# Forward pass of a four-block hybrid sequence model over 256 tokens

A Trainium2 kernel in Tile, and a series of changes to it. Each change is traced through the code, then its result is given.

The kernel holds 256 tokens of width 2048 in `h` and takes them through a gated-recurrence block, an mLSTM block and two blocks with state-space mixing, attention, cross-attention and a feed-forward part. Each projection reads fp32 weights by DMA into tag `raw`, splits them into `F32R` high and low halves on ScalarE and VectorE, and sums three products in PSUM tiles of tag `acc`. Activations are transposed on TensorE by `to_features` and kept as pairs from `new_pair`, each tile of which takes one of the 25 slots of tag `u`. Dependencies between accesses of the same buffer are tracked, and `load` in addition calls `tc.keep_in_program_order` on its DMA. Slots of one tag go out in the order in which the code first writes the tiles.

## The inputs

The reference program's inputs, by name, type and shape:

~~~text
x: float32 [1, 256, 2048]
p: float32 [2, 1, 256, 256]
e_norm: float32 [1, 2048]
e_w_in: float32 [1, 2048, 6144]
a_lb_logits: float32 [2, 1024]
a_norm: float32 [1, 1024]
b_conv_w: float32 [1, 4, 1024]
b_conv_b: float32 [1, 1024]
b_w_r: float32 [1, 8, 128, 128]
b_b_r: float32 [1, 1024]
b_w_i: float32 [1, 8, 128, 128]
b_b_i: float32 [1, 1024]
b_lambda: float32 [1, 1024]
e_w_out: float32 [1, 2048, 2048]
o_norm: float32 [1, 2048]
o_w_in: float32 [1, 2048, 8208]
c_conv_w: float32 [1, 4, 2048]
c_conv_b: float32 [1, 2048]
c_b_i: float32 [1, 8]
c_b_f: float32 [1, 8]
c_norm: float32 [1, 2048]
o_w_out: float32 [1, 2048, 2048]
ple_w: float32 [2, 256, 2048]
ple_norm: float32 [2, 2048]
ple_gate_w: float32 [2, 2048, 2048]
final_norm: float32 [2048]
mem_2: float32 [1, 256, 2048]
positions_2: int32 [1, 256]
attn_norm_g_2: float32 [2, 2048]
w_in_2: float32 [2, 2048, 3664]
conv_w_2: float32 [2, 4, 1536]
conv_b_2: float32 [2, 1536]
dt_bias_2: float32 [2, 16]
a_log_2: float32 [2, 16]
d_skip_2: float32 [2, 16]
ssd_norm_g_2: float32 [2, 1024]
q_a_norm_g_2: float32 [2, 512]
w_q_b_2: float32 [2, 512, 1536]
kv_a_norm_g_2: float32 [2, 512]
w_kv_b_2: float32 [2, 512, 2048]
mla_q_norm_g_2: float32 [2, 192]
mla_k_norm_g_2: float32 [2, 192]
w_out_2: float32 [2, 2048, 2048]
xattn_norm_g_2: float32 [2, 2048]
mem_norm_g_2: float32 [2, 2048]
w_xq_2: float32 [2, 2048, 512]
w_xk_2: float32 [2, 2048, 512]
w_xv_2: float32 [2, 2048, 512]
xq_norm_g_2: float32 [2, 128]
xk_norm_g_2: float32 [2, 128]
w_xo_2: float32 [2, 512, 2048]
ffn_norm_g_2: float32 [2, 2048]
w_gate_2: float32 [2, 2048, 5632]
w_up_2: float32 [2, 2048, 5632]
w_down_2: float32 [2, 5632, 2048]
~~~

## The kernel

This version passes the check below. Parts that the changes do not touch are left out, as marked.

~~~python
from contextlib import ExitStack
import numpy as np
import concourse.bass as bass
from concourse import mybir
F32 = mybir.dt.float32
F32R = mybir.dt.float32r
I32 = mybir.dt.int32
U8 = mybir.dt.uint8
AF = mybir.ActivationFunctionType
ALU = mybir.AluOpType
AX = mybir.AxisListType
PSUM = bass.MemoryType.PSUM
T = 256
D = 2048
KT = 16
EPS = 1e-6
NEG = -1.0e30
ONCE = ("sp_z", "sp_a", "sp_l", "lg_s", "lg_s2", "lg_p", "dtr", "da", "fb", "nf", "lf", "le", "bcum", "ssk", "ssq", "ck",
        "cq", "cq_t", "ckn", "ckr", "ssl", "cl", "cl_t", "sskr", "ssm", "rm", "xks", "xkc", "xkc_t", "xqs", "xqc",
        "xqc_t", "ss2", "r2", "pos", "lmx", "nlam")
HGRN_LEVELS = (1, 2, 4, 8, 16, 32, 64)
TWO_PI = 6.283185307179586
TWO_PI_PARTS = (6.28125, 0.001934051513671875, 1.255422830581665e-06, 2.430840251310684e-10)
PI_IN = 3.1415925
ROUND = 12582912.0
C_IDENT, C_ONES, C_TRI, C_PBIG, C_AMASK, C_INVF = 0, 128, 256, 384, 512, 768
N_CST = 800
def _constants():
    c = np.zeros((128, N_CST), np.float32)
    i = np.arange(128)
    c[:, C_IDENT:C_IDENT + 128] = np.eye(128)
    c[:, C_ONES:C_ONES + 128] = 1.0
    valid = i[None, :] >= i[:, None]
    c[:, C_TRI:C_TRI + 128] = valid
    c[:, C_PBIG:C_PBIG + 128] = np.where(valid, 0.0, -NEG)
    c[:, C_AMASK + 128:C_AMASK + 256] = np.where(i[None, :] <= i[:, None], 0.0, NEG)
    invf = np.float32(1.0) / np.power(
        np.float32(10000.0), np.arange(0, 64, 2, dtype=np.float32) / np.float32(64)
    )
    c[:, C_INVF:C_INVF + 32] = invf[None, :]
    masks = np.zeros((128, len(HGRN_LEVELS) * 64 + 128), np.float32)
    for n, m in enumerate(HGRN_LEVELS):
        blk = np.repeat(np.arange(64 // m), m)
        masks[:, n * 64:(n + 1) * 64] = (i[:, None] // (2 * m) == blk[None, :]) & (i[:, None] % (2 * m) < m)
    masks[:, len(HGRN_LEVELS) * 64:] = np.eye(128)
    return c, masks
def _body(tc, a, cst, msk, out, probe=None):
    nc = tc.nc
    V, S, G, PE = nc.vector, nc.scalar, nc.gpsimd, nc.tensor
    with ExitStack() as ctx:
        def pool(name, bufs, **kw):
            return ctx.enter_context(tc.tile_pool(name=name, bufs=bufs, **kw))
        one = pool("one", 1)
        raw_p = pool("raw", 3)
        hl_p = pool("hl", 5)
        u_p = pool("u", 25)
        w_p = pool("w", 4)
        sm = pool("sm", 2)
        acc_p = pool("acc", 4, space=PSUM)
        tr_p = pool("tr", 2, space=PSUM)
        mx_p = pool("mx", 2, space=PSUM)
        def hp():
            return tc.high_priority(offset=4000)
        def unit(shape, dt=F32, name="u"):
            return u_p.tile(shape, dt, tag="u", name=name)
        def wtile(shape, name="w"):
            return w_p.tile(shape, F32, tag="w", name=name)
        def small(shape, name):
            p = one if name in ONCE else sm
            return p.tile(shape, F32, tag=name, name=name)
        def tr_tile(shape):
            return tr_p.tile(shape, F32, tag="tr", name="tr")
        def mx_tile(shape):
            return mx_p.tile(shape, F32, tag="mx", name="mx")
        mm = PE.matmul
        def load(dst, src):
            tc.keep_in_program_order(nc.sync.dma_start(dst, src))
        cc = one.tile([128, N_CST], F32, name="cc")
        mk = one.tile([128, len(HGRN_LEVELS) * 64 + 128], U8, name="mk")
        ident = cc[:, C_IDENT:C_IDENT + 128]
        ones = cc[:, C_ONES:C_ONES + 128]
        tri = cc[:, C_TRI:C_TRI + 128]
        mh = one.tile([128, 16], F32, name="mh")
        h = one.tile([128, 2, D], F32, name="h")
        vcols = one.tile([128, 120 + 128 * 3], F32, name="vcols")
        def first_loads(c):
            nc.sync.dma_start(
                h[:, :, c * 512:(c + 1) * 512],
                a["x"][0, :, c * 512:(c + 1) * 512].rearrange("(m p) n -> p m n", p=128),
            )
        def rows(name, l=None):
            ap = a[name] if l is None else a[name][l]
            if len(ap.shape) == 1:
                n = ap.shape[0] // 128
                return n, ap.rearrange("(r c) -> r c", c=128)
            if ap.shape[0] == 1:
                return ap.shape[1] // 128, ap[0].rearrange("(r c) -> r c", c=128)
            k, n = ap.shape
            return k * n // 128, ap.rearrange("k (r c) -> (k r) c", c=128)
        col = {}
        def load_cols(base, specs):
            stage = wtile([128, 128], "stage")
            r0 = 0
            for key, (n, ap) in specs:
                load(stage[r0:r0 + n, :], ap)
                col[key] = base + r0
                r0 += n
            ps = tr_tile([128, 128])
            PE.transpose(ps[:, :r0], stage[:r0, :], cc[:r0, C_IDENT:C_IDENT + r0])
            V.tensor_copy(vcols[:, base:base + r0], ps[:, :r0])
        def vc(key, i=0):
            j = col[key] + i
            return vcols[:, j:j + 1]
        with tc.high_priority(offset=1000000):
            first_loads(0)
            nc.sync.dma_start(cc[:, 0:256], cst[:, 0:256])
            load_cols(0, [("e_norm", rows("e_norm"))])
            for c in range(1, 4):
                first_loads(c)
            V.memset(mh, -0.5)
        def wload(w, k0, nk, n0, nn):
            with hp():
                raw = raw_p.tile([128, 4, 512], F32, tag="raw", name="raw")
                nc.sync.dma_start(
                    raw[:, :nk, :nn],
                    w[k0 * 128:(k0 + nk) * 128, n0:n0 + nn].rearrange("(k p) n -> p k n", p=128),
                )
                res = []
                for i in range(0, nk, 2):
                    e = min(i + 2, nk)
                    hi = hl_p.tile([128, 2, 512], F32R, tag="hi", name="whi")
                    lo = hl_p.tile([128, 2, 512], F32R, tag="lo", name="wlo")
                    S.activation(hi[:, :e - i, :nn], raw[:, i:e, :nn], AF.Copy)
                    V.tensor_tensor(
                        lo[:, :e - i, :nn], raw[:, i:e, :nn], hi[:, :e - i, :nn].bitcast(F32), ALU.subtract
                    )
                    res += [(k0 + i + j, hi[:, j, :], lo[:, j, :]) for j in range(e - i)]
            return res
        def groups(ks):
            res, i = [], 0
            while i < len(ks):
                j = i
                while j + 1 < len(ks) and ks[j + 1] == ks[j] + 1 and j + 1 - i < 4:
                    j += 1
                res.append((ks[i], j + 1 - i))
                i = j + 1
            return res
        def tokens_by_cols(xt, ks, w, n0, nn):
            ps = [acc_p.tile([128, 512], F32, tag="acc", name="acc") for _ in range(2)]
            i, last = 0, len(ks) - 1
            for k0, nk in groups(ks):
                for k, hi, lo in wload(w, k0, nk, n0, nn):
                    xh, xl = xt(k)
                    for m in range(2):
                        s = slice(m * 128, m * 128 + 128)
                        mm(ps[m][:, :nn], xh[:, s], hi[:, :nn], start=i == 0, stop=False)
                        mm(ps[m][:, :nn], xh[:, s], lo[:, :nn], start=False, stop=False)
                        mm(ps[m][:, :nn], xl[:, s], hi[:, :nn], start=False, stop=i == last)
                    i += 1
            return [p[:, :nn] for p in ps]
        def cols_by_tokens(xt, ks, w, n0):
            ps = [acc_p.tile([128, 512], F32, tag="acc", name="acc") for _ in range(4)]
# ... lines 163 to 177 left out
        def new_pair():
            return unit([128, 4, T], F32R, "thi"), unit([128, 4, T], F32R, "tlo")
        def reader(pairs, k_off=0):
            return lambda k: (pairs[(k - k_off) // 4][0][:, k % 4, :], pairs[(k - k_off) // 4][1][:, k % 4, :])
        def split(hi, lo, src, gain=None):
            if gain is None:
                S.activation(hi, src, AF.Copy)
                V.tensor_tensor(lo, src, hi.bitcast(F32), ALU.subtract)
            else:
                S.activation(hi, src, AF.Copy, scale=gain)
                V.scalar_tensor_tensor(lo, src, gain, hi.bitcast(F32), ALU.mult, ALU.subtract)
        def to_features(src, gain=None):
            hi, lo = new_pair()
            with hp():
                for b in range(2):
                    ps = tr_tile([128, 2, T])
                    for j in range(2):
                        for m in range(2):
                            PE.transpose(ps[:, j, m * 128:(m + 1) * 128], src(m, b * 2 + j), ident)
                    if gain is None:
                        split(hi[:, 2 * b:2 * b + 2, :], lo[:, 2 * b:2 * b + 2, :], ps)
                    else:
                        for j in range(2):
                            split(hi[:, 2 * b + j, :], lo[:, 2 * b + j, :], ps[:, j, :], gain(b * 2 + j))
            return hi, lo
        def h_tile(c):
            return lambda m, j: h[:, m, c * 512 + j * 128:c * 512 + (j + 1) * 128]
        junk = one.tile([128, 512], F32, name="junk")
        def sumsq(dst, src):
            n = 1
            for s in src.shape[1:]:
                n *= s
            S.activation(junk[:, :n], src, AF.Square, accum_out=dst)
        def rsqrt(dst, src, n, scale):
            tmp = small([128, 16], "rsq")
            V.tensor_scalar(tmp[:, :n], src, scale, EPS, ALU.mult, ALU.add)
            G.tensor_tensor(dst, tmp[:, :n], mh[:, :n], ALU.pow)
        def flat(ap):
            return ap.rearrange("p a b -> p (a b)")
        def row_scale(ss, n):
            ms = small([128, 2], "ms")
            r = small([128, 2], "r")
            V.tensor_reduce(ms, ss, AX.X, ALU.add)
            rsqrt(r, ms, 2, 1.0 / n)
            return r
        def broadcast_rows(r):
            rb = wtile([128, 2, 128], "rb")
            rbc = one.tile([128, T], F32, tag="rbc", name="rbc")
            for m in range(2):
                V.tensor_scalar(rb[:, m, :], ident, r[:, m:m + 1], None, ALU.mult)
            ps = tr_tile([128, T])
            mm(ps, ones, flat(rb), start=True, stop=True)
            V.tensor_copy(rbc, ps)
            return rbc
        def res_add(ps, c):
            with hp():
                for m in range(2):
                    hs = h[:, m, c * 512:(c + 1) * 512]
                    V.tensor_tensor(hs, ps[m], hs, ALU.add)
        def res_sumsq(ss, c):
            for m in range(2):
                sumsq(ss[:, m, c:c + 1], h[:, m, c * 512:(c + 1) * 512])
        def evac_rbc(ps, rbc, name):
            u = unit([128, 4, T], F32, name)
            with hp():
                for q in range(4):
                    V.tensor_tensor(u[:, q, :], ps[q], rbc, ALU.mult)
            return u
        def log1p(dst, z, shape):
            s = small(shape, "lg_s")
            s2 = small(shape, "lg_s2")
            p = small(shape, "lg_p")
            V.tensor_scalar(s, z, 2.0, None, ALU.add)
            V.reciprocal(s, s)
# ... lines 252 to 259 left out
            V.tensor_tensor(dst, p, s, ALU.mult)
        def exp_neg_abs(dst, y, shape):
            ab = small(shape, "sp_a")
            V.scalar_tensor_tensor(ab, y, -1.0, y, ALU.mult, ALU.max)
            S.activation(dst, ab, AF.Exp, scale=-1.0)
        def softplus(dst, y, shape):
            z = small(shape, "sp_z")
            exp_neg_abs(z, y, shape)
            lg = small(shape, "sp_l")
            log1p(lg, z, shape)
            V.scalar_tensor_tensor(dst, y, 0.0, lg, ALU.max, ALU.add)
        def conv_taps(x, bias, tap, ntile, rows_per_tap, t0, dst):
            for q in range(ntile):
                V.tensor_scalar(
                    dst[:, q, :], x[:, q, :], vc(tap, 3 * rows_per_tap + t0 + q), vc(bias, t0 + q), ALU.mult, ALU.add
                )
                for d in (1, 2, 3):
                    V.scalar_tensor_tensor(
                        dst[:, q, d:], x[:, q, :T - d], vc(tap, (3 - d) * rows_per_tap + t0 + q),
                        dst[:, q, d:], ALU.mult, ALU.add,
                    )
        def ple(i):
            pt = wtile([128, 2, T], "pt")
            load(pt, a["p"][i, 0].rearrange("(m p) n -> p m n", p=128))
            gb = [unit([128, 1024], F32, "pgain") for _ in range(2)]
            for j in range(2):
                load(gb[j], a["ple_norm"][i, j * 1024:(j + 1) * 1024].partition_broadcast(128))
            hl = unit([128, 2, 2, T], F32R, "pT")
            ps = tr_tile([128, 2, T])
            for j in range(2):
                for m in range(2):
                    PE.transpose(ps[:, j, m * 128:(m + 1) * 128], pt[:, m, j * 128:(j + 1) * 128], ident)
            split(hl[:, 0], hl[:, 1], ps)
            ss = small([128, 2, 4], "pss")
            pl = []
            for c in range(4):
                pp = tokens_by_cols(lambda k: (hl[:, 0, k, :], hl[:, 1, k, :]), [0, 1], a["ple_w"][i], c * 512, 512)
                u = unit([128, 2, 512], F32, "pl")
                for m in range(2):
                    with hp():
                        V.tensor_copy(u[:, m, :], pp[m])
                    sumsq(ss[:, m, c:c + 1], u[:, m, :])
                pl.append(u)
            r = row_scale(ss, D)
            for c in range(4):
                for m in range(2):
                    V.scalar_tensor_tensor(
                        pl[c][:, m, :], pl[c][:, m, :], r[:, m:m + 1],
                        gb[c // 2][:, (c % 2) * 512:(c % 2 + 1) * 512], ALU.mult, ALU.mult,
                    )
            return pl
        def ple_gate(i, pairs, pl, after):
            for c in range(4):
                ps = tokens_by_cols(reader(pairs), K16, a["ple_gate_w"][i], c * 512, 512)
                with hp():
                    for m in range(2):
                        sg = wtile([128, 512], "sg")
                        S.activation(sg, ps[m], AF.Sigmoid)
                        V.tensor_tensor(sg, sg, pl[c][:, m, :], ALU.mult)
                        hs = h[:, m, c * 512:(c + 1) * 512]
                        V.tensor_tensor(hs, sg, hs, ALU.add)
                after(c)
        def block2_cols(l):
            load_cols(248 + 128 * l, [
                (f"attn{l}", rows("attn_norm_g_2", l)), (f"scw{l}", rows("conv_w_2", l)),
                (f"scb{l}", rows("conv_b_2", l)), (f"ssd{l}", rows("ssd_norm_g_2", l)),
                (f"qa{l}", rows("q_a_norm_g_2", l)), (f"kva{l}", rows("kv_a_norm_g_2", l)),
                (f"xq{l}", rows("xq_norm_g_2", l)), (f"xk{l}", rows("xk_norm_g_2", l)),
                (f"mq{l}", (1, a["mla_q_norm_g_2"][l:l + 1, 0:128])),
                (f"mk{l}", (1, a["mla_k_norm_g_2"][l:l + 1, 0:128])),
                (f"xn{l}", rows("xattn_norm_g_2", l)), (f"mn{l}", rows("mem_norm_g_2", l)),
            ])
        ss = small([128, 2, 4], "ss")
        xp = []
        for c in range(4):
            xp.append(to_features(h_tile(c), lambda j, c=c: vc("e_norm", c * 4 + j)))
            res_sumsq(ss, c)
        r = row_scale(ss, D)
        rbc = broadcast_rows(r)
        xt = reader(xp)
        w_in = a["e_w_in"][0]
        load_cols(16, [
            ("lb", rows("a_lb_logits")), ("bcw", rows("b_conv_w", 0)),
            ("bcb", rows("b_conv_b")), ("bbr", rows("b_b_r")), ("bbi", rows("b_b_i")),
            ("lam", rows("b_lambda")), ("a_norm", rows("a_norm")), ("o_norm", rows("o_norm")),
        ])
        load(cc[:, 256:N_CST], cst[:, 256:N_CST])
        mkf = unit([128, len(HGRN_LEVELS) * 64 + 128], F32, "mkf")
        load(mkf, msk)
        V.tensor_copy(mk, mkf)
        lb = one.tile([128, 8], F32, name="lb")
        oml = one.tile([128, 8], F32, name="oml")
        sp4 = one.tile([128, 8], F32, name="sp4")
        l0 = vcols[:, col["lb"]:col["lb"] + 8]
        l1 = vcols[:, col["lb"] + 8:col["lb"] + 16]
        lmx = small([128, 8], "lmx")
        le = small([128, 2, 8], "le")
# ... lines 357 to 361 left out
        V.reciprocal(lmx, lmx)
        V.tensor_tensor(lb, le[:, 0, :], lmx, ALU.mult)
        V.tensor_tensor(oml, le[:, 1, :], lmx, ALU.mult)
        nlam = small([128, 8], "nlam")
        V.tensor_scalar(nlam, vcols[:, col["lam"]:col["lam"] + 8], -1.0, None, ALU.mult)
        softplus(sp4, nlam, [128, 8])
        V.tensor_scalar(sp4, sp4, 4.0, None, ALU.mult)
        def hgrn_half(hf):
            ps = cols_by_tokens(xt, K16, w_in, hf * 512)
            q = evac_rbc(ps, rbc, "q")
            sg = unit([128, 4, T], F32, "sg")
            S.activation(sg, q, AF.Sigmoid)
            V.tensor_tensor(q, q, sg, ALU.mult)
            ps = cols_by_tokens(xt, K16, w_in, 1024 + hf * 512)
            k = evac_rbc(ps, rbc, "k")
            pf = sg
            S.activation(pf, k, AF.Sigmoid)
            S.activation(k, k, AF.Sigmoid, scale=-1.0)
            for j in range(4):
                i = hf * 4 + j
                V.tensor_scalar(pf[:, j, :], pf[:, j, :], oml[:, i:i + 1], lb[:, i:i + 1], ALU.mult, ALU.add)
                V.tensor_scalar(k[:, j, :], k[:, j, :], oml[:, i:i + 1], None, ALU.mult)
            ps = tokens_by_cols(xt, K16, w_in, 2048 + hf * 512, 512)
            v = unit([128, 2, 512], F32, "v")
            with hp():
                for m in range(2):
                    S.activation(v[:, m, :], ps[m], AF.Copy, scale=r[:, m:m + 1])
            return q, k, pf, v
        def hgrn_mix(q, k, pf, v):
            sf = unit([128, 4, T], F32, "sf")
# ... lines 392 to 395 left out
            G.memset(pb, 0.0)
            for n, m in enumerate(HGRN_LEVELS + (128,)):
                def halves(u):
                    return flat(u).rearrange("p (b two m) -> p b two m", two=2, m=m)
# ... lines 400 to 465 left out
                    sumsq(ss[:, m, j:j + 1], y[:, m, j * 128:(j + 1) * 128])
            rs = small([128, 2, 4], "hrs")
            rsqrt(flat(rs), flat(ss), 8, 1.0 / 128)
            return y, rs
        def hgrn_out(hf, y, rs):
            ps = tokens_by_cols(xt, K16, w_in, 3072 + hf * 512, 512)
            g = unit([128, 2, 512], F32, "g")
            with hp():
                for m in range(2):
                    S.activation(g[:, m, :], ps[m], AF.Sigmoid, scale=r[:, m:m + 1])
                    V.scalar_tensor_tensor(g[:, m, :], ps[m], r[:, m:m + 1], g[:, m, :], ALU.mult, ALU.mult)
            for m in range(2):
                for j in range(4):
                    s = slice(j * 128, (j + 1) * 128)
                    V.scalar_tensor_tensor(y[:, m, s], y[:, m, s], rs[:, m, j:j + 1], g[:, m, s], ALU.mult, ALU.mult)
            return to_features(
                lambda m, j: y[:, m, j * 128:(j + 1) * 128], lambda j: vc("a_norm", hf * 4 + j)
            )
        def lru_mix(hf):
            ps = cols_by_tokens(xt, K16, w_in, 4096 + hf * 512)
            xb = evac_rbc(ps, rbc, "xb")
            xc = unit([128, 4, T], F32, "xc")
            conv_taps(xb, "bcb", "bcw", 4, 8, hf * 4, xc)
            bw = unit([128, 2, 4, 128], F32, "bw")
            for g, nm in enumerate(("b_w_r", "b_w_i")):
                load(bw[:, g], a[nm][0, hf * 4:(hf + 1) * 4].rearrange("n c d -> c n d"))
            th = unit([128, 4, T], F32, "th")
            gi = unit([128, 4, T], F32, "gi")
            for g, (dst, bias) in enumerate(((th, "bbr"), (gi, "bbi"))):
                for b in range(2):
                    gp = mx_tile([128, 2, T])
                    with hp():
                        for j in range(2):
                            mm(gp[:, j, :], bw[:, g, b * 2 + j, :], xc[:, b * 2 + j, :], start=True, stop=True)
                    for j in range(2):
                        q = b * 2 + j
                        S.activation(dst[:, q, :], gp[:, j, :], AF.Sigmoid, bias=vc(bias, hf * 4 + q))
            for q in range(4):
                S.activation(th[:, q, :], th[:, q, :], AF.Tanh, scale=sp4[:, hf * 4 + q:hf * 4 + q + 1])
            G.tensor_tensor(gi, gi, xc, ALU.mult)
            rec = unit([128, 4, T], F32, "rec")
# ... lines 507 to 517 left out
            return hs
        def lru_out(hf, hs):
            ps = cols_by_tokens(xt, K16, w_in, 5120 + hf * 512)
            z = evac_rbc(ps, rbc, "z")
            sg = unit([128, 4, T], F32, "sg")
            S.activation(sg, z, AF.Sigmoid)
            V.tensor_tensor(z, z, hs, ALU.mult)
            V.tensor_tensor(z, z, sg, ALU.mult)
            hi, lo = new_pair()
            split(hi, lo, z)
            return hi, lo
# ... lines 529 to 535 left out
        for hf in range(2):
            yp[hf] = hgrn_out(hf, *st[hf])
            yp[2 + hf] = lru_out(hf, lr[hf])
        if probe: probe("y0T", yp)
        pl = ple(0)
        def mix_out(yp, ks, w, gain, ss=None, add_after=None):
            xp = []
            for c in range(4):
                ps = tokens_by_cols(reader(yp), ks, w, c * 512, 512)
                res_add(ps, c)
                xp.append(to_features(h_tile(c), None if gain is None else (lambda j, c=c: gain(c * 4 + j))))
                if ss is not None:
                    res_sumsq(ss, c)
            return xp
        ks0 = [0, 1, 2, 3, 8, 9, 10, 11, 4, 5, 6, 7, 12, 13, 14, 15]
        hp_ = mix_out(yp, ks0, a["e_w_out"][0], None)
        if probe: probe("mix0", h)
        ss = small([128, 2, 4], "ss")
        xp = []
        def after0(c):
            xp.append(to_features(h_tile(c), lambda j: vc("o_norm", c * 4 + j)))
            res_sumsq(ss, c)
        ple_gate(0, hp_, pl, after0)
        if probe: probe("ple0", h)
        if probe and probe.stop == "ple0": return
        r = row_scale(ss, D)
        rbc = broadcast_rows(r)
        xt = reader(xp)
        w_in1 = a["o_w_in"][0]
        load_cols(120, [
            ("ccw", rows("c_conv_w", 0)), ("ccb", rows("c_conv_b")), ("c_norm", rows("c_norm")),
            ("ffn0", rows("ffn_norm_g_2", 0)), ("ffn1", rows("ffn_norm_g_2", 1)),
        ])
        gbias = one.tile([128, 2, 8], F32, name="gbias")
        load(gbias[:, 0, :], a["c_b_i"][0].partition_broadcast(128))
        load(gbias[:, 1, :], a["c_b_f"][0].partition_broadcast(128))
        li = one.tile([128, 2, 8], F32, name="li")
        fb = small([128, 2, 8], "fb")
        gps = tokens_by_cols(xt, K16, w_in1, 8192, 16)
        with hp():
            for m in range(2):
                for dst, g in ((li, 0), (fb, 1)):
                    V.scalar_tensor_tensor(
                        dst[:, m, :], gps[m][:, g * 8:(g + 1) * 8], r[:, m:m + 1], gbias[:, g, :], ALU.mult, ALU.add
                    )
        nf = small([128, 2, 8], "nf")
# ... lines 582 to 585 left out
        def cumsum_rows(dst, src, n):
            ps = mx_tile([128, 2, n])
            with hp():
                mm(ps[:, 0, :], tri, src[:, 0, :], start=True, stop=True)
                mm(ps[:, 1, :], ones, src[:, 0, :], start=True, stop=False)
                mm(ps[:, 1, :], tri, src[:, 1, :], start=False, stop=True)
            V.tensor_copy(dst, ps)
        def rows_to_lanes(src, n):
            ps = tr_tile([128, T])
            with hp():
                for m in range(2):
                    PE.transpose(ps[:n, m * 128:(m + 1) * 128], src[:, m, :], ident)
            return ps[:n, :]
        def lane_broadcast(src, i, n, dst):
            mm(dst, cc[0:n, C_IDENT + i:C_IDENT + i + 1].to_broadcast([n, 128]), src, start=True, stop=True)
        bcum = small([128, 2, 8], "bcum")
        gt = one.tile([128, 2, 8], F32, name="gt")
# ... lines 603 to 605 left out
        glane = one.tile([16, T], F32, tag="lane0", name="glane")
        V.tensor_copy(glane[:8, :], gl)
        mlane = one.tile([16, T], F32, name="mlane")
        V.tensor_tensor_scan(mlane[:8, :], glane[:8, :], glane[:8, :], 0.0, ALU.max, ALU.max)
        em = one.tile([128, 2, 8], F32, name="em")
        ps = tr_tile([128, 2, 8])
        with hp():
            for m in range(2):
                PE.transpose(ps[:, m, :], mlane[:8, m * 128:(m + 1) * 128], cc[:8, C_IDENT:C_IDENT + 8])
        V.tensor_tensor(em, ps, bcum, ALU.add)
        S.activation(em, em, AF.Exp, scale=-1.0)
        def qk_part(c):
            ps = cols_by_tokens(xt, K16, w_in1, c * 512)
            x = evac_rbc(ps, rbc, "qk")
            y = unit([128, 4, T], F32, "qkc")
            conv_taps(x, "ccb", "ccw", 4, 16, c * 4, y)
            S.activation(x, y, AF.Sigmoid)
            V.tensor_tensor(y, y, x, ALU.mult)
            return y
        def v_part(c):
            ps = tokens_by_cols(xt, K16, w_in1, 2048 + c * 512, 512)
            v = unit([128, 2, 2, 256], F32, "v")
            with hp():
                for m in range(2):
                    S.activation(v[:, m].rearrange("p a b -> p (a b)"), ps[m], AF.Copy, scale=r[:, m:m + 1])
            return v
        def mlstm_half(hf):
            q = qk_part(hf)
            k = qk_part(2 + hf)
            vs = [v_part(hf * 2 + c) for c in range(2)]
            yn = []
            ss = small([128, 2, 4], "mss")
            den = small([128, 2, 4], "mden")
            for c in range(2):
                e = [wtile([128, 384], "e") for _ in range(2)]
                for j in range(2):
                    hd = hf * 4 + c * 2 + j
                    mb = tr_tile([128, T])
                    with hp():
                        lane_broadcast(mlane[:8, :], hd, 8, mb)
                    V.scalar_tensor_tensor(
                        e[j][:, 0:256], mb, gt[:, 0, hd:hd + 1], cc[:, C_PBIG:C_PBIG + 256], ALU.subtract, ALU.max
                    )
                    V.scalar_tensor_tensor(
# ... lines 650 to 660 left out
                for j in range(2):
                    i = c * 2 + j
                    for m in range(2):
                        o = mx_tile([128, 257])
                        with hp():
# ... lines 666 to 669 left out
                            for src, rhs in ((slice(0, 256), None), (slice(256, 257), ones[:, 0:1])):
                                for n, (lt, st) in enumerate(parts):
                                    mm(
                                        o[:, src], lt, vs[c][:, st, j, :] if rhs is None else rhs,
                                        start=n == 0, stop=n == len(parts) - 1,
                                    )
                        S.copy(y[:, m, j, :], o[:, 0:256])
# ... lines 677 to 680 left out
            V.scalar_tensor_tensor(dn, den, -1.0, den, ALU.mult, ALU.max)
            V.tensor_tensor(dn, dn, em[:, :, hf * 4:hf * 4 + 4], ALU.max)
            V.reciprocal(dn, dn)
            V.tensor_tensor(dd, dn, dn, ALU.mult)
            V.tensor_tensor(dd, dd, ss, ALU.mult)
            rsqrt(flat(s8), flat(dd), 8, 1.0 / 256)
            V.tensor_tensor(s8, s8, dn, ALU.mult)
            return yn, s8
        def mlstm_out(c, y, s8):
            g = unit([128, 2, 2, 256], F32, "g")
            for n, off in ((0, 4096), (1, 6144)):
                ps = tokens_by_cols(xt, K16, w_in1, off + c * 512, 512)
                with hp():
                    for m in range(2):
                        gm = g[:, m].rearrange("p a b -> p (a b)")
                        if n == 0:
                            S.activation(gm, ps[m], AF.Sigmoid, scale=r[:, m:m + 1])
                        else:
                            sg = wtile([128, 512], "sg")
                            S.activation(sg, ps[m], AF.Sigmoid, scale=r[:, m:m + 1])
                            V.scalar_tensor_tensor(sg, ps[m], r[:, m:m + 1], sg, ALU.mult, ALU.mult)
                            V.tensor_tensor(gm, gm, sg, ALU.mult)
            for m in range(2):
                for j in range(2):
                    i = (c % 2) * 2 + j
                    V.scalar_tensor_tensor(
                        y[:, m, j, :], y[:, m, j, :], s8[:, m, i:i + 1], g[:, m, j, :], ALU.mult, ALU.mult
                    )
            return to_features(
                lambda m, j: y[:, m, j // 2, (j % 2) * 128:(j % 2 + 1) * 128], lambda j: vc("c_norm", c * 4 + j)
            )
        res = [mlstm_half(hf) for hf in range(2)]
        yp = [mlstm_out(c, res[c // 2][0][c % 2], res[c // 2][1]) for c in range(4)]
        if probe: probe("y1T", yp)
        pl = ple(1)
        hp_ = mix_out(yp, K16, a["o_w_out"][0], None)
        if probe: probe("mix1", h)
        gfb = [unit([128, 1024], F32, "gfb") for _ in range(2)]
        for j in range(2):
            load(gfb[j], a["final_norm"][j * 1024:(j + 1) * 1024].partition_broadcast(128))
        ss = small([128, 2, 4], "ss")
        ss2 = small([128, 2, 4], "ss2")
        xp = []
        block2_cols(0)
        def after1(c):
            res_sumsq(ss, c)
            with hp():
                for m in range(2):
                    hs = h[:, m, c * 512:(c + 1) * 512]
                    V.tensor_tensor(hs, hs, gfb[c // 2][:, (c % 2) * 512:(c % 2 + 1) * 512], ALU.mult)
            xp.append(to_features(h_tile(c), lambda j: vc("attn0", c * 4 + j)))
            res_sumsq(ss2, c)
# ... lines 733 to 741 left out
        V.tensor_tensor(r, r1, r2, ALU.mult)
        for m in range(2):
            V.tensor_scalar(h[:, m, :], h[:, m, :], r1[:, m:m + 1], None, ALU.mult)
        if probe: probe("x2", h)
        if probe and probe.stop == "x2": return
        pos_i = one.tile([128, 2], I32, name="pos_i")
        load(pos_i, a["positions_2"][0].rearrange("(m p) -> p m", p=128))
        pos = small([128, 2], "pos")
        V.tensor_copy(pos, pos_i)
        sin = one.tile([128, 2, 32], F32, name="sin")
        cos = one.tile([128, 2, 32], F32, name="cos")
        turns = one.tile([128, 2, 32], F32, name="turns")
        invf = cc[:, C_INVF:C_INVF + 32]
        for m in range(2):
            V.tensor_scalar(sin[:, m, :], invf, pos[:, m:m + 1], None, ALU.mult)
# ... lines 757 to 765 left out
        mixcols = one.tile([128, 3, 16], F32, name="mixcols")
        rgain = one.tile([128, 2, 64], F32, name="rgain")
        rtab = one.tile([128, 2, 2, 4, 32], F32, name="rtab")
        for l in range(2):
            w_in2 = a["w_in_2"][l]
            rbc = broadcast_rows(r)
            xt = reader(xp)
            if l == 0:
                block2_cols(1)
            for n, nm in enumerate(("dt_bias_2", "a_log_2", "d_skip_2")):
                load(mixcols[:, n, :], a[nm][l].partition_broadcast(128))
            for n, nm in enumerate(("mla_q_norm_g_2", "mla_k_norm_g_2")):
                load(rgain[:, n, :], a[nm][l, 128:192].partition_broadcast(128))
            for n in range(2):
                for m in range(2):
                    g1, g2 = rgain[:, n, 0:32], rgain[:, n, 32:64]
                    for t, (cs, gg) in enumerate(((cos, g1), (sin, g2), (cos, g2), (sin, g1))):
                        G.tensor_tensor(rtab[:, n, m, t, :], cs[:, m, :], gg, ALU.mult)
            S.activation(mixcols[:, 1, :], mixcols[:, 1, :], AF.Exp)
            dtr = small([128, 2, 16], "dtr")
            qa = unit([128, 2, 512], F32, "qa")
            kva = unit([128, 2, 512], F32, "kva")
            kr = one.tile([128, 2, 64], F32, tag="kr", name="kr")
            segs = ((0, 16, dtr), (16, 528, qa), (528, 1040, kva), (1040, 1104, kr))
            for c in range(3):
                lo_c, hi_c = c * 368, (c + 1) * 368
                ps = tokens_by_cols(xt, K16, w_in2, 2560 + lo_c, 368)
                with hp():
# ... lines 794 to 821 left out
            def ssd_conv(c):
                ps = cols_by_tokens(xt, K16, w_in2, 1024 + c * 512)
                x = evac_rbc(ps, rbc, "xbc")
                y = unit([128, 4, T], F32, "xbcc")
                conv_taps(x, f"scb{l}", f"scw{l}", 4, 12, c * 4, y)
                S.activation(y, y, AF.Silu)
                return y
# ... lines 829 to 837 left out
            dt = one.tile([128, 2, 16], F32, tag="dt", name="dt")
            da = small([128, 2, 16], "da")
            acum = one.tile([128, 2, 16], F32, tag="acum", name="acum")
# ... lines 841 to 847 left out
            alane = one.tile([16, T], F32, tag="lane0", name="alane")
# ... lines 849 to 877 left out
                    def tb(t):
                        return rtab[:, n, m, t, :].unsqueeze(1).to_broadcast([128, heads, 32])
# ... lines 880 to 909 left out
            kr1 = one.tile([128, 2, 64], F32, tag="kr1", name="kr1")
# ... lines 911 to 931 left out
            for src, dst in ((qrr, qrT), (krr, krT)):
                for b in range(2):
# ... lines 934 to 942 left out
                    V.tensor_copy(dst[:, b * 2:b * 2 + 2, :], ps)
            def softmax(parts, scale, nm):
                n = len(parts)
                mxr = small([128, 4], nm + "m")
# ... lines 947 to 995 left out
            for g in range(2):
# ... lines 997 to 1005 left out
                for m in range(2):
                    def per_head(ap):
                        return ap.unsqueeze(2).to_broadcast([128, 8, 64])
                    gs = slice(g * 8, g * 8 + 8)
# ... lines 1010 to 1049 left out
            for g in range(2):
# ... lines 1051 to 1063 left out
                ))
            if probe: probe(f"ys{l}T", ypair + mla)
            ss = small([128, 2, 4], "ss")
            xp = mix_out(ypair + mla, K16[8:] + K16[:8], a["w_out_2"][l], lambda i: vc(f"xn{l}", i), ss)
            if probe: probe(f"bm{l}", h)
            if probe and probe.stop == f"bm{l}": return
            ssm = small([128, 2, 4], "ssm")
            mp = []
            for c in range(4):
                mu = unit([128, 2, 512], F32, "mem")
                load(
                    mu, a["mem_2"][0, :, c * 512:(c + 1) * 512].rearrange("(m p) n -> p m n", p=128)
                )
                for m in range(2):
                    sumsq(ssm[:, m, c:c + 1], mu[:, m, :])
                mp.append(to_features(
                    lambda m, j: mu[:, m, j * 128:(j + 1) * 128], lambda j: vc(f"mn{l}", c * 4 + j)
# ... lines 1081 to 1085 left out
            r = row_scale(ss, D)
            def heads_norm(ps, rr, nm):
                u = unit([128, 2, 512], F32, nm)
                s4 = small([128, 2, 4], nm + "s")
                for m in range(2):
                    with hp():
                        S.copy(u[:, m, :], ps[m])
                    for j in range(4):
                        sumsq(s4[:, m, j:j + 1], u[:, m, j * 128:(j + 1) * 128])
                c4 = chained(s4, 4, 128, lambda m: rr[:, m:m + 1].to_broadcast([128, 4]), nm + "c")
                return u, c4
            def heads_T(u, gain, nm):
                t = unit([128, 4, T], F32, nm)
                for b in range(2):
# ... lines 1100 to 1126 left out
                               start=True, stop=True)
                    softmax(
                        [(p[:, b * 2 + j, :], ps[:, j, :]) for j in range(2)], cqx[:, m, b * 2:b * 2 + 2], "xa"
                    )
                pu.append(p)
            ps = tokens_by_cols(reader(mp), K16, a["w_xv_2"][l], 0, 512)
            xv = unit([128, 2, 512], F32, "xv")
            with hp():
                for m in range(2):
                    S.activation(xv[:, m, :], ps[m], AF.Copy, scale=rm[:, m:m + 1])
            hi, lo = new_pair()
            for b in range(2):
                op = mx_tile([128, 2, T])
                for j in range(2):
                    hd = b * 2 + j
                    ps = tr_tile([128, 2, T])
                    with hp():
                        for m in range(2):
                            for n in range(2):
                                PE.transpose(
                                    ps[:, n, m * 128:(m + 1) * 128], pu[m][:, hd, n * 128:(n + 1) * 128], ident
                                )
                    pt = wtile([128, 2, T], "pt")
                    S.copy(pt, ps)
                    with hp():
                        for n in range(2):
                            mm(op[:, j, :], xv[:, n, hd * 128:(hd + 1) * 128], pt[:, n, :], start=n == 0, stop=n == 1)
                split(hi[:, b * 2:b * 2 + 2, :], lo[:, b * 2:b * 2 + 2, :], op)
            ss = small([128, 2, 4], "ss")
            xp = mix_out([(hi, lo)], [0, 1, 2, 3], a["w_xo_2"][l], lambda i: vc(f"ffn{l}", i), ss)
            if probe: probe(f"bx{l}", h)
            if probe and probe.stop == f"bx{l}": return
            r = row_scale(ss, D)
            rbc = broadcast_rows(r)
            xt = reader(xp)
            ss = small([128, 2, 4], "ss")
            nxt = []
            for c0, c1 in ((0, 6), (6, 11)):
# ... lines 1165 to 1178 left out
                for c in range(4):
                    ps = tokens_by_cols(at, list(range(c0 * 4, c1 * 4)), a["w_down_2"][l], c * 512, 512)
                    res_add(ps, c)
                    if c0 and l == 0:
                        nxt.append(to_features(h_tile(c), lambda j: vc("attn1", c * 4 + j)))
                        res_sumsq(ss, c)
                    if c0 and l == 1:
                        for m in range(2):
                            s = slice(c * 512, (c + 1) * 512)
                            nc.sync.dma_start(out[0, m * 128:(m + 1) * 128, s], h[:, m, s])
            if probe: probe(f"bf{l}", h)
            if probe and probe.stop == f"bf{l}": return
            xp = nxt
            if l == 0:
                r = row_scale(ss, D)
def kernel(**inputs):
    import concourse.bacc as bacc
    import concourse.tile as tile
# ... lines 1197 to 1199 left out
    def add(name, arr):
        arr = np.ascontiguousarray(arr)
        arrays[name] = arr
        return nc.dram_tensor(name, arr.shape, mybir.dt.from_np(arr.dtype), kind="ExternalInput").ap()
    for name, arr in inputs.items():
        aps[name] = add("in_" + name, arr)
    consts, masks = _constants()
    cst = add("const_f32", consts)
    msk = add("const_masks", masks)
    out = nc.dram_tensor("out", (1, T, D), F32, kind="ExternalOutput").ap()
    with tile.TileContext(nc) as tc:
        _body(tc, aps, cst, msk, out)
    r = run_bass_kernel_spmd(nc, [arrays], core_ids=[0])
    return r.results[0]["out"]
~~~

## The check

Each version is built for the chip and then run in the instruction-level simulator with its race detector on. The run must end, and the outputs must be finite and agree with the reference within bounds. A version can fail by a data race (a PSUM bank conflict among them), a semaphore race, a deadlock, NaN or inf, wrong values, a read of memory that it has not written, or a refusal by the build. The simulator fills memory that was never written with NaN and refuses most reads of bytes that still belong to an earlier tile. Tile gives a tile its slot at its first write; tiles of one tag take their slots in the order in which the code first writes them, while other ready work may be reordered; a deadlock over slots is found when the kernel is built.

## Change 1, to the kernel above

~~~diff
--- before.py
+++ after.py
@@ -1071,7 +1071,7 @@
             mp = []
             for c in range(4):
                 mu = unit([128, 2, 512], F32, "mem")
-                load(
+                nc.sync.dma_start(
                     mu, a["mem_2"][0, :, c * 512:(c + 1) * 512].rearrange("(m p) n -> p m n", p=128)
                 )
                 for m in range(2):
@@ -1205,7 +1205,7 @@
         aps[name] = add("in_" + name, arr)
     consts, masks = _constants()
     cst = add("const_f32", consts)
-    msk = add("const_masks", masks)
+    msk = add("const_u8", masks)
     out = nc.dram_tensor("out", (1, T, D), F32, kind="ExternalOutput").ap()
     with tile.TileContext(nc) as tc:
         _body(tc, aps, cst, msk, out)
~~~

The change issues the `mem_2` load into `mu` with a plain `nc.sync.dma_start` instead of the program-ordered `load`, and renames the DRAM tensor for the masks from `const_masks` to `const_u8`. Two things are to be checked: whether the `mu` loads take their slots of tag `u` without a deadlock when free of that order, and whether the element type of `masks` still matches `mkf`.

`mu` comes from `unit`, so each takes one of the 25 slots of tag `u`, and those go out in code order: when a `mu` asks, every earlier `u` tile has its slot. At this loop `xp` holds four pairs, eight slots. The 16 k-blocks of `ypair + mla` hold eight more until the matmuls of `mix_out` end. Those matmuls need tags `raw`, `hi`, `lo` and `acc`, none of which a `mu` takes.

Each `mu` is freed by two `sumsq` reads and the transposes of `to_features`; `xp`, `mp` and all four `mu` come to 8 + 8 + 4 = 20 slots. `load` ordered the DMA only against other DMAs. Without it no other `load` is tied to a waiting `mu`, and its readers still depend on its write, so no circle forms.

`masks` is made by `np.zeros(..., np.float32)`, and `add` takes the type from `arr.dtype`; the name is a label, distinct from `const_f32`, `out` and the `in_` names. Source and `mkf` are both fp32 with 576 columns. The DMA casts nothing, and `V.tensor_copy(mk, mkf)` still does the conversion to `U8`.

Verdict: it passes the check.

Result: the version passed the check.

## Change 2, to the kernel above

~~~diff
--- before.py
+++ after.py
@@ -53,7 +53,8 @@
         one = pool("one", 1)
         raw_p = pool("raw", 3)
         hl_p = pool("hl", 5)
-        u_p = pool("u", 25)
+        u_p = pool("u", 16)
+        d_p = pool("d", 9)
         w_p = pool("w", 4)
         sm = pool("sm", 2)
         acc_p = pool("acc", 4, space=PSUM)
@@ -63,6 +64,8 @@
             return tc.high_priority(offset=4000)
         def unit(shape, dt=F32, name="u"):
             return u_p.tile(shape, dt, tag="u", name=name)
+        def dunit(shape, dt=F32, name="d"):
+            return d_p.tile(shape, dt, tag="d", name=name)
         def wtile(shape, name="w"):
             return w_p.tile(shape, F32, tag="w", name=name)
         def small(shape, name):
@@ -238,7 +241,7 @@
             for m in range(2):
                 sumsq(ss[:, m, c:c + 1], h[:, m, c * 512:(c + 1) * 512])
         def evac_rbc(ps, rbc, name):
-            u = unit([128, 4, T], F32, name)
+            u = dunit([128, 4, T], F32, name)
             with hp():
                 for q in range(4):
                     V.tensor_tensor(u[:, q, :], ps[q], rbc, ALU.mult)
@@ -382,7 +385,7 @@
                 V.tensor_scalar(pf[:, j, :], pf[:, j, :], oml[:, i:i + 1], lb[:, i:i + 1], ALU.mult, ALU.add)
                 V.tensor_scalar(k[:, j, :], k[:, j, :], oml[:, i:i + 1], None, ALU.mult)
             ps = tokens_by_cols(xt, K16, w_in, 2048 + hf * 512, 512)
-            v = unit([128, 2, 512], F32, "v")
+            v = dunit([128, 2, 512], F32, "v")
             with hp():
                 for m in range(2):
                     S.activation(v[:, m, :], ps[m], AF.Copy, scale=r[:, m:m + 1])
@@ -469,7 +472,7 @@
             return y, rs
         def hgrn_out(hf, y, rs):
             ps = tokens_by_cols(xt, K16, w_in, 3072 + hf * 512, 512)
-            g = unit([128, 2, 512], F32, "g")
+            g = dunit([128, 2, 512], F32, "g")
             with hp():
                 for m in range(2):
                     S.activation(g[:, m, :], ps[m], AF.Sigmoid, scale=r[:, m:m + 1])
@@ -624,7 +627,7 @@
             return y
         def v_part(c):
             ps = tokens_by_cols(xt, K16, w_in1, 2048 + c * 512, 512)
-            v = unit([128, 2, 2, 256], F32, "v")
+            v = dunit([128, 2, 2, 256], F32, "v")
             with hp():
                 for m in range(2):
                     S.activation(v[:, m].rearrange("p a b -> p (a b)"), ps[m], AF.Copy, scale=r[:, m:m + 1])
@@ -687,7 +690,7 @@
             V.tensor_tensor(s8, s8, dn, ALU.mult)
             return yn, s8
         def mlstm_out(c, y, s8):
-            g = unit([128, 2, 2, 256], F32, "g")
+            g = dunit([128, 2, 2, 256], F32, "g")
             for n, off in ((0, 4096), (1, 6144)):
                 ps = tokens_by_cols(xt, K16, w_in1, off + c * 512, 512)
                 with hp():
@@ -783,8 +786,8 @@
                         G.tensor_tensor(rtab[:, n, m, t, :], cs[:, m, :], gg, ALU.mult)
             S.activation(mixcols[:, 1, :], mixcols[:, 1, :], AF.Exp)
             dtr = small([128, 2, 16], "dtr")
-            qa = unit([128, 2, 512], F32, "qa")
-            kva = unit([128, 2, 512], F32, "kva")
+            qa = dunit([128, 2, 512], F32, "qa")
+            kva = dunit([128, 2, 512], F32, "kva")
             kr = one.tile([128, 2, 64], F32, tag="kr", name="kr")
             segs = ((0, 16, dtr), (16, 528, qa), (528, 1040, kva), (1040, 1104, kr))
             for c in range(3):
@@ -1130,7 +1133,7 @@
                     )
                 pu.append(p)
             ps = tokens_by_cols(reader(mp), K16, a["w_xv_2"][l], 0, 512)
-            xv = unit([128, 2, 512], F32, "xv")
+            xv = dunit([128, 2, 512], F32, "xv")
             with hp():
                 for m in range(2):
                     S.activation(xv[:, m, :], ps[m], AF.Copy, scale=rm[:, m:m + 1])
~~~

The change splits the 25 buffers of `u_p` into 16 there and nine in a new pool `d_p`, and moves the outputs of `evac_rbc` and several `v`, `g`, `qa`, `kva` and `xv` tiles to the latter. Two things are to be checked: whether the tiles left on tag `u` never need more than 16 slots at once, and whether those on tag `d` never need more than nine.

`new_pair` still takes two tiles of tag `u`, which now has 16 slots. Before the feed-forward loop, `mix_out` leaves four pairs in `xp`: eight slots, read through `xt = reader(xp)`, which is not remade before the next layer. The first trip of `for c0, c1 in ((0, 6), (6, 11))` ends in `tokens_by_cols(at, list(range(c0 * 4, c1 * 4)), ...)` over 24 k-blocks. `at` is set in lines left out; taken as a `reader`, which serves four from one pair, it needs six pairs, 12 tiles, live beside the eight of `xp`: 20 against 16.

Four hidden pairs fill the tag, 8 + 8 = 16, and the high half of the fifth waits. Those four pairs are read by all four column passes. Pass 0 sums over all 24 blocks, so it cannot end without pairs five and six. Passes 0 and 1 take two `acc` tiles each, all four, so passes 2 and 3 cannot begin and free a pair. `xp` must stay for the chunks still to be computed. Each side waits for the other.

The tiles moved to tag `d` take no part in this circle; nine slots there neither open it nor close it. The schedule cannot be completed.

Verdict: it deadlocks.

Result: the version deadlocked.

~~~text
DeadlockException: Deadlock detected!
Tile thi_16336 (needed by I-16339, InstActivation from kernel.py::187) is waiting for a slot of tag 'u' of pool 'u' (bufs=16); all of that tag's slots are held by thi_13685, thi_13745, thi_13805, thi_13865, thi_14384, thi_14872, thi_15360, thi_15848, tlo_13686, tlo_13746, tlo_13806, tlo_13866, tlo_14385, tlo_14873, tlo_15361, tlo_15849.
Tile raw_17281 (needed by I-17282, InstDMACopy from kernel.py::127) is waiting for a slot of tag 'raw' (without tag= or offset=, a tile's tag is its name) of pool 'raw' (bufs=3); all of that tag's slots are held by raw_17175, raw_17209, raw_17247.
Tile whi_17181 (needed by I-17183, InstActivation from kernel.py::136) is waiting for a slot of tag 'hi' of pool 'hl' (bufs=5); all of that tag's slots are held by whi_16969, whi_16973, whi_17003, whi_17007, whi_17177.
[cut]
~~~

## Change 3, to the kernel above

~~~diff
--- before.py
+++ after.py
@@ -111,13 +111,12 @@
         def vc(key, i=0):
             j = col[key] + i
             return vcols[:, j:j + 1]
-        with tc.high_priority(offset=1000000):
-            first_loads(0)
-            nc.sync.dma_start(cc[:, 0:256], cst[:, 0:256])
-            load_cols(0, [("e_norm", rows("e_norm"))])
-            for c in range(1, 4):
-                first_loads(c)
-            V.memset(mh, -0.5)
+        load_cols(0, [
+            ("e_norm", rows("e_norm")), ("lb", rows("a_lb_logits")), ("bcw", rows("b_conv_w", 0)),
+            ("bcb", rows("b_conv_b")), ("bbr", rows("b_b_r")), ("bbi", rows("b_b_i")),
+            ("lam", rows("b_lambda")), ("a_norm", rows("a_norm")), ("o_norm", rows("o_norm")),
+        ])
+        V.memset(mh, -0.5)
         def wload(w, k0, nk, n0, nn):
             with hp():
                 raw = raw_p.tile([128, 4, 512], F32, tag="raw", name="raw")
~~~

The change replaces the high-priority opening block, with its `first_loads` calls and its DMA into `cc[:, 0:256]`, by one `load_cols(0, ...)` over nine parameters, and keeps `V.memset(mh, -0.5)`. Two things are to be checked: whether `h` and `cc[:, 0:256]` are written before their first reads, and whether the columns of `vcols` that `col` names stay consistent with the later `load_cols(16, ...)`.

`first_loads` holds the only DMA into `h`, and after the change no line calls it. `nc.sync.dma_start(cc[:, 0:256], cst[:, 0:256])` is gone too; the later `load` fills only `cc[:, 256:N_CST]`. `res_add` and `ple_gate` write `h`, but from its own old value and only later.

In the first loop `res_sumsq(ss, c)` runs `S.activation(junk[:, :n], src, AF.Square, accum_out=dst)` on `h[:, m, 0:512]` at `c = 0`. It has no producer, so it waits for nothing and may go ahead of the splits, which wait for transposes. The missing identity is a second fault, met later: the transpose in `load_cols` must first wait for nine DMAs into `stage`, and the `h` transposes take their `tr` tiles behind it. The Square therefore reads `h` first, and no byte of it was ever written.

The columns do agree. `e_norm` takes 0 to 15 and the other eight keys follow in the same order up to 119, so `load_cols(16, ...)` gives each key its old index and rewrites the same columns. The token data is what is missing.

Verdict: it reads memory that it has not written, or goes out of bounds.

Result: the version read memory that it had not written, or went out of bounds.

~~~text
RuntimeError: Attempt to read data for sbuf tensor h_85 (id: 9) accessed memory that's uninitialized
~~~

## Change 4, to the kernel above

~~~diff
--- before.py
+++ after.py
@@ -111,13 +111,12 @@
         def vc(key, i=0):
             j = col[key] + i
             return vcols[:, j:j + 1]
-        with tc.high_priority(offset=1000000):
-            first_loads(0)
-            nc.sync.dma_start(cc[:, 0:256], cst[:, 0:256])
-            load_cols(0, [("e_norm", rows("e_norm"))])
-            for c in range(1, 4):
-                first_loads(c)
-            V.memset(mh, -0.5)
+        load_cols(0, [
+            ("e_norm", rows("e_norm")), ("lb", rows("a_lb_logits")), ("bcw", rows("b_conv_w", 0)),
+            ("bcb", rows("b_conv_b")), ("bbr", rows("b_b_r")), ("bbi", rows("b_b_i")),
+            ("lam", rows("b_lambda")), ("a_norm", rows("a_norm")), ("o_norm", rows("o_norm")),
+        ])
+        V.memset(mh, -0.5)
         def wload(w, k0, nk, n0, nn):
             with hp():
                 raw = raw_p.tile([128, 4, 512], F32, tag="raw", name="raw")
@@ -280,10 +279,10 @@
                     )
         def ple(i):
             pt = wtile([128, 2, T], "pt")
-            load(pt, a["p"][i, 0].rearrange("(m p) n -> p m n", p=128))
+            nc.sync.dma_start(pt, a["p"][i, 0].rearrange("(m p) n -> p m n", p=128))
             gb = [unit([128, 1024], F32, "pgain") for _ in range(2)]
             for j in range(2):
-                load(gb[j], a["ple_norm"][i, j * 1024:(j + 1) * 1024].partition_broadcast(128))
+                nc.sync.dma_start(gb[j], a["ple_norm"][i, j * 1024:(j + 1) * 1024].partition_broadcast(128))
             hl = unit([128, 2, 2, T], F32R, "pT")
             ps = tr_tile([128, 2, T])
             for j in range(2):
@@ -338,14 +337,9 @@
         rbc = broadcast_rows(r)
         xt = reader(xp)
         w_in = a["e_w_in"][0]
-        load_cols(16, [
-            ("lb", rows("a_lb_logits")), ("bcw", rows("b_conv_w", 0)),
-            ("bcb", rows("b_conv_b")), ("bbr", rows("b_b_r")), ("bbi", rows("b_b_i")),
-            ("lam", rows("b_lambda")), ("a_norm", rows("a_norm")), ("o_norm", rows("o_norm")),
-        ])
-        load(cc[:, 256:N_CST], cst[:, 256:N_CST])
+        nc.sync.dma_start(cc[:, 256:N_CST], cst[:, 256:N_CST])
         mkf = unit([128, len(HGRN_LEVELS) * 64 + 128], F32, "mkf")
-        load(mkf, msk)
+        nc.sync.dma_start(mkf, msk)
         V.tensor_copy(mk, mkf)
         lb = one.tile([128, 8], F32, name="lb")
         oml = one.tile([128, 8], F32, name="oml")
@@ -488,7 +482,7 @@
             conv_taps(xb, "bcb", "bcw", 4, 8, hf * 4, xc)
             bw = unit([128, 2, 4, 128], F32, "bw")
             for g, nm in enumerate(("b_w_r", "b_w_i")):
-                load(bw[:, g], a[nm][0, hf * 4:(hf + 1) * 4].rearrange("n c d -> c n d"))
+                nc.sync.dma_start(bw[:, g], a[nm][0, hf * 4:(hf + 1) * 4].rearrange("n c d -> c n d"))
             th = unit([128, 4, T], F32, "th")
             gi = unit([128, 4, T], F32, "gi")
             for g, (dst, bias) in enumerate(((th, "bbr"), (gi, "bbi"))):
@@ -556,8 +550,6 @@
             xp.append(to_features(h_tile(c), lambda j: vc("o_norm", c * 4 + j)))
             res_sumsq(ss, c)
         ple_gate(0, hp_, pl, after0)
-        if probe: probe("ple0", h)
-        if probe and probe.stop == "ple0": return
         r = row_scale(ss, D)
         rbc = broadcast_rows(r)
         xt = reader(xp)
@@ -567,8 +559,8 @@
             ("ffn0", rows("ffn_norm_g_2", 0)), ("ffn1", rows("ffn_norm_g_2", 1)),
         ])
         gbias = one.tile([128, 2, 8], F32, name="gbias")
-        load(gbias[:, 0, :], a["c_b_i"][0].partition_broadcast(128))
-        load(gbias[:, 1, :], a["c_b_f"][0].partition_broadcast(128))
+        nc.sync.dma_start(gbias[:, 0, :], a["c_b_i"][0].partition_broadcast(128))
+        nc.sync.dma_start(gbias[:, 1, :], a["c_b_f"][0].partition_broadcast(128))
         li = one.tile([128, 2, 8], F32, name="li")
         fb = small([128, 2, 8], "fb")
         gps = tokens_by_cols(xt, K16, w_in1, 8192, 16)
~~~

The change replaces the high-priority opening block by one `load_cols(0, ...)` over nine parameters, drops `load_cols(16, ...)` and the `ple0` probe, and turns several `load` calls into plain `nc.sync.dma_start`. Two things are to be checked: whether the plain DMAs into `gb`, `mkf` and `bw` get their slots of tag `u` without a deadlock, and whether `h` and `cc[:, 0:256]` are written before they are read.

`gb`, `mkf` and `bw` come from `unit`, and slots of tag `u` go out in code order with or without `load`. `mkf` stands beside the eight tiles of `xp` and is freed by `V.tensor_copy(mk, mkf)`. `bw` is freed by the gate matmuls in `lru_mix`, whose other operand `xc` is made before it. At `ple(0)` even eight tiles of `xp` and eight of `yp` with two `gb`, one `hl` and four `pl` make 23 of 25. The plain DMAs lose an order against other DMAs and gain no wait, so they close no circle.

`first_loads` is still defined but never called, and it is the only DMA into `h`. The DMA into `cc[:, 0:256]` is deleted as well, while the remaining one starts at column 256.

The first use of `h` free of any wait is `sumsq` in `res_sumsq(ss, 0)`, an `AF.Square` on ScalarE over `h[:, m, 0:512]`. The identity in `cc` is a second gap, but its first reader, the transpose in `load_cols`, waits for nine DMAs into `stage`, and the transposes of `h` follow that one in tag `tr`. So the Square comes first and takes in 512 columns of `h` that nothing has filled.

Verdict: it reads memory that it has not written, or goes out of bounds.

Result: the version read memory that it had not written, or went out of bounds.

~~~text
RuntimeError: Attempt to read data for sbuf tensor h_85 (id: 9) accessed memory that's uninitialized
~~~

## Change 5, to the kernel above

~~~diff
--- before.py
+++ after.py
@@ -745,7 +745,7 @@
         if probe: probe("x2", h)
         if probe and probe.stop == "x2": return
         pos_i = one.tile([128, 2], I32, name="pos_i")
-        load(pos_i, a["positions_2"][0].rearrange("(m p) -> p m", p=128))
+        nc.sync.dma_start(pos_i, a["positions_2"][0].rearrange("(m p) -> p m", p=128))
         pos = small([128, 2], "pos")
         V.tensor_copy(pos, pos_i)
         sin = one.tile([128, 2, 32], F32, name="sin")
@@ -773,9 +773,9 @@
             if l == 0:
                 block2_cols(1)
             for n, nm in enumerate(("dt_bias_2", "a_log_2", "d_skip_2")):
-                load(mixcols[:, n, :], a[nm][l].partition_broadcast(128))
+                nc.sync.dma_start(mixcols[:, n, :], a[nm][l].partition_broadcast(128))
             for n, nm in enumerate(("mla_q_norm_g_2", "mla_k_norm_g_2")):
-                load(rgain[:, n, :], a[nm][l, 128:192].partition_broadcast(128))
+                nc.sync.dma_start(rgain[:, n, :], a[nm][l, 128:192].partition_broadcast(128))
             for n in range(2):
                 for m in range(2):
                     g1, g2 = rgain[:, n, 0:32], rgain[:, n, 32:64]
~~~

The change issues the loads of `pos_i`, `mixcols` and `rgain` with plain `nc.sync.dma_start` instead of `load`, so they are no longer kept in program order. Two things are to be checked: whether the second layer's writes of `mixcols` and `rgain` wait for every first-layer reader of those single buffers, and whether the freed DMAs can be reordered among the remaining `load` calls without a deadlock.

`mixcols` and `rgain` are each made once by `one.tile`, before `for l in range(2)`, so both layers use the same bytes. In layer 0 three DMAs fill `mixcols` and two fill `rgain`; the `AF.Exp` on `mixcols[:, 1, :]` and the `G.tensor_tensor` calls into `rtab` read them. Layer 1 writes the same slices again.

Accesses of one tile are tracked, so a write waits for every earlier read of its bytes, whichever engine made it. That edge comes from the access history and not from `load`, which adds only an order among DMAs. The layer-1 DMAs still stand behind all layer-0 readers, and `V.tensor_copy(pos, pos_i)` still stands behind the DMA into `pos_i`.

`pos_i`, `mixcols` and `rgain` have names of their own in the pool `one`, one tile against one slot each, so none of these DMAs competes for a slot. For its data each waits only on work earlier in the code. The remaining `load` calls, such as those into `stage` and `mu`, stay as they are, and these 11 DMAs, one for `pos_i` and five in each layer, lose the order that `load` gave them. Taking waits away adds no edge that could close a circle.

Verdict: it passes the check.

Result: the version passed the check.

## Change 6, on top of change 5

~~~diff
--- before.py
+++ after.py
@@ -38,7 +38,7 @@
         np.float32(10000.0), np.arange(0, 64, 2, dtype=np.float32) / np.float32(64)
     )
     c[:, C_INVF:C_INVF + 32] = invf[None, :]
-    masks = np.zeros((128, len(HGRN_LEVELS) * 64 + 128), np.float32)
+    masks = np.zeros((128, len(HGRN_LEVELS) * 64 + 128), np.uint8)
     for n, m in enumerate(HGRN_LEVELS):
         blk = np.repeat(np.arange(64 // m), m)
         masks[:, n * 64:(n + 1) * 64] = (i[:, None] // (2 * m) == blk[None, :]) & (i[:, None] % (2 * m) < m)
@@ -102,7 +102,7 @@
             stage = wtile([128, 128], "stage")
             r0 = 0
             for key, (n, ap) in specs:
-                load(stage[r0:r0 + n, :], ap)
+                nc.sync.dma_start(stage[r0:r0 + n, :], ap)
                 col[key] = base + r0
                 r0 += n
             ps = tr_tile([128, 128])
@@ -111,13 +111,12 @@
         def vc(key, i=0):
             j = col[key] + i
             return vcols[:, j:j + 1]
-        with tc.high_priority(offset=1000000):
-            first_loads(0)
-            nc.sync.dma_start(cc[:, 0:256], cst[:, 0:256])
-            load_cols(0, [("e_norm", rows("e_norm"))])
-            for c in range(1, 4):
-                first_loads(c)
-            V.memset(mh, -0.5)
+        load_cols(0, [
+            ("e_norm", rows("e_norm")), ("lb", rows("a_lb_logits")), ("bcw", rows("b_conv_w", 0)),
+            ("bcb", rows("b_conv_b")), ("bbr", rows("b_b_r")), ("bbi", rows("b_b_i")),
+            ("lam", rows("b_lambda")), ("a_norm", rows("a_norm")), ("o_norm", rows("o_norm")),
+        ])
+        V.memset(mh, -0.5)
         def wload(w, k0, nk, n0, nn):
             with hp():
                 raw = raw_p.tile([128, 4, 512], F32, tag="raw", name="raw")
@@ -280,10 +279,10 @@
                     )
         def ple(i):
             pt = wtile([128, 2, T], "pt")
-            load(pt, a["p"][i, 0].rearrange("(m p) n -> p m n", p=128))
+            nc.sync.dma_start(pt, a["p"][i, 0].rearrange("(m p) n -> p m n", p=128))
             gb = [unit([128, 1024], F32, "pgain") for _ in range(2)]
             for j in range(2):
-                load(gb[j], a["ple_norm"][i, j * 1024:(j + 1) * 1024].partition_broadcast(128))
+                nc.sync.dma_start(gb[j], a["ple_norm"][i, j * 1024:(j + 1) * 1024].partition_broadcast(128))
             hl = unit([128, 2, 2, T], F32R, "pT")
             ps = tr_tile([128, 2, T])
             for j in range(2):
@@ -338,15 +337,8 @@
         rbc = broadcast_rows(r)
         xt = reader(xp)
         w_in = a["e_w_in"][0]
-        load_cols(16, [
-            ("lb", rows("a_lb_logits")), ("bcw", rows("b_conv_w", 0)),
-            ("bcb", rows("b_conv_b")), ("bbr", rows("b_b_r")), ("bbi", rows("b_b_i")),
-            ("lam", rows("b_lambda")), ("a_norm", rows("a_norm")), ("o_norm", rows("o_norm")),
-        ])
-        load(cc[:, 256:N_CST], cst[:, 256:N_CST])
-        mkf = unit([128, len(HGRN_LEVELS) * 64 + 128], F32, "mkf")
-        load(mkf, msk)
-        V.tensor_copy(mk, mkf)
+        nc.sync.dma_start(cc[:, 256:N_CST], cst[:, 256:N_CST])
+        nc.sync.dma_start(mk, msk)
         lb = one.tile([128, 8], F32, name="lb")
         oml = one.tile([128, 8], F32, name="oml")
         sp4 = one.tile([128, 8], F32, name="sp4")
@@ -488,7 +480,7 @@
             conv_taps(xb, "bcb", "bcw", 4, 8, hf * 4, xc)
             bw = unit([128, 2, 4, 128], F32, "bw")
             for g, nm in enumerate(("b_w_r", "b_w_i")):
-                load(bw[:, g], a[nm][0, hf * 4:(hf + 1) * 4].rearrange("n c d -> c n d"))
+                nc.sync.dma_start(bw[:, g], a[nm][0, hf * 4:(hf + 1) * 4].rearrange("n c d -> c n d"))
             th = unit([128, 4, T], F32, "th")
             gi = unit([128, 4, T], F32, "gi")
             for g, (dst, bias) in enumerate(((th, "bbr"), (gi, "bbi"))):
@@ -567,8 +559,8 @@
             ("ffn0", rows("ffn_norm_g_2", 0)), ("ffn1", rows("ffn_norm_g_2", 1)),
         ])
         gbias = one.tile([128, 2, 8], F32, name="gbias")
-        load(gbias[:, 0, :], a["c_b_i"][0].partition_broadcast(128))
-        load(gbias[:, 1, :], a["c_b_f"][0].partition_broadcast(128))
+        nc.sync.dma_start(gbias[:, 0, :], a["c_b_i"][0].partition_broadcast(128))
+        nc.sync.dma_start(gbias[:, 1, :], a["c_b_f"][0].partition_broadcast(128))
         li = one.tile([128, 2, 8], F32, name="li")
         fb = small([128, 2, 8], "fb")
         gps = tokens_by_cols(xt, K16, w_in1, 8192, 16)
@@ -717,7 +709,7 @@
         if probe: probe("mix1", h)
         gfb = [unit([128, 1024], F32, "gfb") for _ in range(2)]
         for j in range(2):
-            load(gfb[j], a["final_norm"][j * 1024:(j + 1) * 1024].partition_broadcast(128))
+            nc.sync.dma_start(gfb[j], a["final_norm"][j * 1024:(j + 1) * 1024].partition_broadcast(128))
         ss = small([128, 2, 4], "ss")
         ss2 = small([128, 2, 4], "ss2")
         xp = []
@@ -1071,7 +1063,7 @@
             mp = []
             for c in range(4):
                 mu = unit([128, 2, 512], F32, "mem")
-                load(
+                nc.sync.dma_start(
                     mu, a["mem_2"][0, :, c * 512:(c + 1) * 512].rearrange("(m p) n -> p m n", p=128)
                 )
                 for m in range(2):
@@ -1205,7 +1197,7 @@
         aps[name] = add("in_" + name, arr)
     consts, masks = _constants()
     cst = add("const_f32", consts)
-    msk = add("const_masks", masks)
+    msk = add("const_u8", masks)
     out = nc.dram_tensor("out", (1, T, D), F32, kind="ExternalOutput").ap()
     with tile.TileContext(nc) as tc:
         _body(tc, aps, cst, msk, out)
~~~

The change makes `masks` uint8 and loads them straight into `mk`, turns most remaining `load` calls into plain `nc.sync.dma_start`, and replaces the high-priority opening block and `load_cols(16, ...)` by one `load_cols(0, ...)`. Two things are to be checked: whether every part of `h` and `cc` is written before its first read, and whether the plain DMAs into `stage`, `gb`, `bw`, `gfb` and `mu` get slots without a deadlock.

The deleted block called `first_loads` for `c` from 0 to 3, which covered all 2048 columns of `h`, and loaded `cc[:, 0:256]`. The definition of `first_loads` stays, but no call does, and the remaining DMA into `cc` covers columns 256 to 799. The `masks` path is sound: uint8 in DRAM into `mk`, which is `U8`.

`res_sumsq(ss, 0)` reads `h[:, m, 0:512]` by `S.activation(junk[:, :n], src, AF.Square, accum_out=dst)`. With no writer before it there is nothing to wait for, and it is ready from the start. The empty identity in `cc` is a second fault. Its first reader is the transpose in `load_cols`, held back by nine DMAs into `stage`, and the transposes of `h` come after it in tag `tr`. The Square reaches unfilled bytes of `h` first.

The slots hold. `stage` has one of four slots of tag `w`, freed by its transpose. On tag `u`, `gb` adds two tiles in `ple` and `bw` one, freed by the gate matmuls. With `gfb` live, `hp_`, `pl`, `gfb` and `xp` make 8 + 4 + 2 + 8 = 22 of 25; the `mu` loop needs 20. The build finishes, and the program starts on a residual stream that was never loaded.

Verdict: it reads memory that it has not written, or goes out of bounds.

Result: the version read memory that it had not written, or went out of bounds.

~~~text
RuntimeError: Attempt to read data for sbuf tensor h_85 (id: 9) accessed memory that's uninitialized
~~~
